# Rescheduling of the mixer's norm sums, gate work, head splits, weight splits and softmax combines, with the two chunk-decay products merged into one

A Trainium2 kernel in raw Bass, reviewed for correctness before it was run.

## The reference

~~~python
import math
import jax, jax.numpy as jnp
from jax import lax
import numpy as np
D_MODEL = 1024
BATCH = 1
SEQ = 512
DEPTH = 2
CHUNK = 64
Q_BLOCK = 128
EPS = 1e-6
GLA_WIDTH = D_MODEL // 2
GLA_HEADS = 4
GLA_DK = GLA_WIDTH // 2 // GLA_HEADS
GLA_DV = GLA_WIDTH // GLA_HEADS
GLA_RANK = 16
GLA_TAU = 16.0
DIFF_WIDTH = D_MODEL - GLA_WIDTH
DIFF_HEADS = 4
DIFF_DH = DIFF_WIDTH // DIFF_HEADS // 2
DIFF_DV = 2 * DIFF_DH
D_FF = ((8 * D_MODEL // 3 + 127) // 128) * 128
CONV_W = 3
IN_SPLITS = (GLA_HEADS * GLA_DK, GLA_HEADS * GLA_DK, GLA_WIDTH, GLA_WIDTH, GLA_RANK,
             2 * DIFF_HEADS * DIFF_DH, 2 * DIFF_HEADS * DIFF_DH, DIFF_HEADS * DIFF_DV)
IN_COLS = sum(IN_SPLITS)
kernel_name = "hybrid_gla_diffattn_convffn_chunk_causal"
def rms_norm(x, g):
    xf = x.astype(jnp.float32)
    y = xf * lax.rsqrt(jnp.mean(xf * xf, axis=-1, keepdims=True) + EPS)
    return (y * g.astype(jnp.float32)).astype(x.dtype)
def split_cols(p):
    offs, acc = [], 0
    for s in IN_SPLITS[:-1]:
        acc += s
        offs.append(acc)
    return jnp.split(p, offs, axis=-1)
def gla_mixer(q, k, v, r, gate_low, w_gk_up, b_gk, norm_g):
    B, S, _ = q.shape
    N = S // CHUNK
    f32 = jnp.float32
    log_a = jax.nn.log_sigmoid((gate_low @ w_gk_up + b_gk).astype(f32)) / GLA_TAU
    def heads(t, d):
        return t.reshape(B, N, CHUNK, GLA_HEADS, d).transpose(0, 3, 1, 2, 4).astype(f32)
    qh = heads(q, GLA_DK) * (GLA_DK ** -0.5)
    kh = heads(k, GLA_DK)
    vh = heads(v, GLA_DV)
    la = heads(log_a, GLA_DK)
    cum = jnp.cumsum(la, axis=3)
    total = cum[:, :, :, -1:, :]
    k_dec = kh * jnp.exp(total - cum)
    q_dec = qh * jnp.exp(total)
    a_intra = jnp.einsum('bhncd,bhnsd->bhncs', qh, k_dec)
    o_intra = jnp.einsum('bhncs,bhnse->bhnce', a_intra, vh)
    chunk_kv = jnp.einsum('bhnsd,bhnse->bhnde', k_dec, vh)
    decay = jnp.exp(total[:, :, :, 0, :])
    def step(state, inp):
        d, kv = inp
        return d[..., None] * state + kv, state
    init = jnp.zeros((B, GLA_HEADS, GLA_DK, GLA_DV), f32)
    _, s_prev = lax.scan(step, init, (jnp.moveaxis(decay, 2, 0), jnp.moveaxis(chunk_kv, 2, 0)))
    s_prev = jnp.moveaxis(s_prev, 0, 2)
    o_inter = jnp.einsum('bhncd,bhnde->bhnce', q_dec, s_prev)
    o = (o_intra + o_inter).transpose(0, 2, 3, 1, 4).reshape(B, S, GLA_HEADS, GLA_DV)
    o = rms_norm(o, norm_g).reshape(B, S, GLA_WIDTH)
    return (o * jax.nn.silu(r.astype(f32))).astype(q.dtype)
def diff_mixer(q, k, v, q_norm_g, k_norm_g, lam_q1, lam_k1, lam_q2, lam_k2, sub_g, lambda_init):
    B, S, _ = q.shape
    f32 = jnp.float32
    NB = S // Q_BLOCK
    qh = rms_norm(q.reshape(B, S, DIFF_HEADS, 2, DIFF_DH).astype(f32), q_norm_g) * (DIFF_DH ** -0.5)
    kh = rms_norm(k.reshape(B, S, DIFF_HEADS, 2, DIFF_DH).astype(f32), k_norm_g)
    qh = qh.transpose(0, 2, 3, 1, 4)
    kh = kh.transpose(0, 2, 3, 1, 4)
    vh = v.reshape(B, S, DIFF_HEADS, DIFF_DV).transpose(0, 2, 1, 3).astype(f32)
    lam = (jnp.exp(jnp.sum(lam_q1.astype(f32) * lam_k1.astype(f32)))
           - jnp.exp(jnp.sum(lam_q2.astype(f32) * lam_k2.astype(f32))) + lambda_init)
    qb = qh.reshape(B, DIFF_HEADS, 2, NB, Q_BLOCK, DIFF_DH).transpose(3, 0, 1, 2, 4, 5)
    key_chunk = jnp.arange(S) // CHUNK
    def block(args):
        q_blk, i = args
        s = jnp.einsum('bhjqd,bhjkd->bhjqk', q_blk, kh)
        q_chunk = (i * Q_BLOCK + jnp.arange(Q_BLOCK)) // CHUNK
        mask = key_chunk[None, :] <= q_chunk[:, None]
        p = jax.nn.softmax(jnp.where(mask, s, -jnp.inf), axis=-1)
        a = p[:, :, 0] - lam * p[:, :, 1]
        return jnp.einsum('bhqk,bhke->bhqe', a, vh)
    o = lax.map(block, (qb, jnp.arange(NB)))
    o = o.transpose(1, 0, 3, 2, 4).reshape(B, S, DIFF_HEADS, DIFF_DV)
    o = rms_norm(o, sub_g) * (1.0 - lambda_init)
    return o.reshape(B, S, DIFF_WIDTH).astype(q.dtype)
def conv_ffn(h, w_up, conv_w, conv_b, w_down):
    u = h @ w_up
    C = u.shape[-1]
    u = lax.conv_general_dilated(u, conv_w[:, None, :], window_strides=(1,),
                                 padding=[(CONV_W - 1, 0)],
                                 dimension_numbers=('NWC', 'WIO', 'NWC'),
                                 feature_group_count=C) + conv_b
    gate, val = jnp.split(u, 2, axis=-1)
    return (jax.nn.silu(gate) * val) @ w_down
def setup_inputs(seed: int = 0) -> dict:
    key = jax.random.key(seed)
    ks = jax.random.split(key, 20)
    f32 = jnp.float32
    nrm = lambda k, shape, s: jax.random.normal(k, shape, f32) * s
    res_scale = (2 * DEPTH) ** -0.5
    return {
        "x": jax.random.normal(ks[0], (BATCH, SEQ, D_MODEL), f32),
        "norm1_g": 1.0 + nrm(ks[1], (DEPTH, D_MODEL), 0.02),
        "w_in": nrm(ks[2], (DEPTH, D_MODEL, IN_COLS), D_MODEL ** -0.5),
        "gla_w_gk_up": nrm(ks[3], (DEPTH, GLA_RANK, GLA_HEADS * GLA_DK), GLA_RANK ** -0.5),
        "gla_b_gk": nrm(ks[4], (DEPTH, GLA_HEADS * GLA_DK), 0.1),
        "gla_norm_g": 1.0 + nrm(ks[5], (DEPTH, GLA_DV), 0.02),
        "diff_q_norm_g": 1.0 + nrm(ks[6], (DEPTH, DIFF_DH), 0.02),
        "diff_k_norm_g": 1.0 + nrm(ks[7], (DEPTH, DIFF_DH), 0.02),
        "diff_lam_q1": nrm(ks[8], (DEPTH, DIFF_DH), 0.1),
        "diff_lam_k1": nrm(ks[9], (DEPTH, DIFF_DH), 0.1),
        "diff_lam_q2": nrm(ks[10], (DEPTH, DIFF_DH), 0.1),
        "diff_lam_k2": nrm(ks[11], (DEPTH, DIFF_DH), 0.1),
        "diff_sub_g": 1.0 + nrm(ks[12], (DEPTH, DIFF_DV), 0.02),
        "w_out": nrm(ks[13], (DEPTH, D_MODEL, D_MODEL), D_MODEL ** -0.5 * res_scale),
        "norm2_g": 1.0 + nrm(ks[14], (DEPTH, D_MODEL), 0.02),
        "ffn_w_up": nrm(ks[15], (DEPTH, D_MODEL, 2 * D_FF), D_MODEL ** -0.5),
        "ffn_conv_w": nrm(ks[16], (DEPTH, CONV_W, 2 * D_FF), CONV_W ** -0.5),
        "ffn_conv_b": nrm(ks[17], (DEPTH, 2 * D_FF), 0.02),
        "ffn_w_down": nrm(ks[18], (DEPTH, D_FF, D_MODEL), D_FF ** -0.5 * res_scale),
    }
def reference(x, norm1_g, w_in, gla_w_gk_up, gla_b_gk, gla_norm_g, diff_q_norm_g, diff_k_norm_g,
              diff_lam_q1, diff_lam_k1, diff_lam_q2, diff_lam_k2, diff_sub_g, w_out, norm2_g,
              ffn_w_up, ffn_conv_w, ffn_conv_b, ffn_w_down):
    for l in range(DEPTH):
        lambda_init = 0.8 - 0.6 * math.exp(-0.3 * l)
        h = rms_norm(x, norm1_g[l])
        g_q, g_k, g_v, g_r, g_low, d_q, d_k, d_v = split_cols(h @ w_in[l])
        o_gla = gla_mixer(g_q, g_k, g_v, g_r, g_low, gla_w_gk_up[l], gla_b_gk[l], gla_norm_g[l])
        o_diff = diff_mixer(d_q, d_k, d_v, diff_q_norm_g[l], diff_k_norm_g[l],
                            diff_lam_q1[l], diff_lam_k1[l], diff_lam_q2[l], diff_lam_k2[l],
                            diff_sub_g[l], lambda_init)
        x = x + jnp.concatenate([o_gla, o_diff], axis=-1) @ w_out[l]
        h2 = rms_norm(x, norm2_g[l])
        x = x + conv_ffn(h2, ffn_w_up[l], ffn_conv_w[l], ffn_conv_b[l], ffn_w_down[l])
    return x
_drawn_inputs = setup_inputs
def setup_inputs(seed=0):
    import zlib
    import numpy as np
    out = dict(_drawn_inputs(seed))
    spreads = {}
    factors = {'norm1_g': 3.041,
     'gla_b_gk': 4.268,
     'gla_norm_g': 8.0,
     'diff_q_norm_g': 7.536,
     'diff_k_norm_g': 7.431,
     'diff_lam_q1': 4.458,
     'diff_lam_q2': 3.177,
     'diff_lam_k2': 4.015,
     'diff_sub_g': 21.966,
     'norm2_g': 4.877,
     'ffn_conv_b': 4.993}
    for name, (base, spread) in spreads.items():
        noise = np.random.default_rng([zlib.crc32(name.encode()), seed]).standard_normal(out[name].shape)
        drawn = base * np.exp(spread * noise) if base else spread * noise
        out[name] = __import__('jax').numpy.asarray(drawn.astype(out[name].dtype))
    for name, factor in factors.items():
        out[name] = (out[name] * factor).astype(out[name].dtype)
    return out
~~~

## The kernel before

This version passed the check below.

Parts that the change does not touch are left out, as marked.

~~~python
from contextlib import ExitStack
import concourse.bass as bass
import numpy as np
from concourse import mybir
F32 = mybir.dt.float32
F32R = mybir.dt.float32r
ALU = mybir.AluOpType
ACT = mybir.ActivationFunctionType
AX_X = mybir.AxisListType.X
P = 128
D = 1024
T = 512
L = 2
CHUNK = 64
EPS = 1e-6
KT = D // P
TT = T // P
NC = T // CHUNK
H = 4
DK = 64
DV = 128
DH = 64
RANK = 16
TAU = 16.0
FF = 2816
FT = FF // P
IN_SPLITS = (H * DK, H * DK, H * DV, H * DV, RANK, 2 * H * DH, 2 * H * DH, H * DV)
AHEAD = 3
RAW = 2
SLOTS = 4
DOWN_BLOCKS = (8, 8, 6)
NEG = -1.0e30
MIXER_UNITS = [("dv", 0), ("dv", 1), ("dv", 2), ("dv", 3), ("q", 0), ("k", 0), ("q", 1), ("k", 1),
               ("q", 2), ("k", 2), ("gk", 0), ("gk", 1), ("gv", 0), ("gv", 1), ("gv", 2), ("gv", 3),
               ("q", 3), ("k", 3), ("gq", 0), ("gq", 1), ("r", 0), ("r", 1), ("r", 2), ("r", 3)]
U_OUT = len(MIXER_UNITS)
U_UP = U_OUT + KT
U_DOWN = U_UP + 2 * FT
UNITS = U_DOWN + 3 * KT
assert UNITS % SLOTS == 0 and U_OUT % SLOTS == 0 and U_UP % SLOTS == 0 and U_DOWN % SLOTS == 0
UNIT_OF = {x: u for u, x in enumerate(MIXER_UNITS)}
PARTS = [[(0, 0), (1, 128)], [(2, 0)], [(3, 0)]]
STEPS = [(h, part) for h in range(H) for part in range(len(PARTS))]
def mid(u):
    return 2 * u
def end(u):
    return 2 * u + 1
PLACES = 2 * U_OUT
SCORES = [mid(u) for u in (7, 8, 9, 10, 11, 12, 13, 14, 15, 19, 20, 21)]
TRANSPOSES = [place + 3 for place in SCORES[:-1]] + [mid(22)]
VALUES = [place + 4 for place in SCORES[:-1]] + [end(22)]
GLA_OUT = [mid(19), end(19), mid(20), end(20)]
SUMS = [("q0", mid(5)), ("k0", mid(6)), ("q1", mid(7)), ("k1", mid(8)), ("q2", mid(9)), ("k2", mid(10)),
        ("d0", mid(12)), ("d1", end(15)), ("q3", mid(17)), ("d2", end(17)), ("k3", mid(18)), ("g0", end(19)),
        ("g1", mid(20)), ("g2", end(20)), ("g3", mid(21)), ("d3", mid(23))]
SUM_OF = {name: e for e, (name, _) in enumerate(SUMS)}
OTHERS = {end(0): [("ss", 0), ("rtok", 0)], end(11): [("low", 0)], end(13): [("z", 0), ("z", 1)],
          end(14): [("suf", 0), ("suf", 1)], end(15): [("dec", 0), ("dec", 1)],
          **{mid(16) + c: [("kv", 2 * c), ("kv", 2 * c + 1)] for c in range(NC // 2)}}
OUT_ORDER = ["d0", "d1", "d2", "g0", "g1", "d3", "g2", "g3"]
HEAD_SPLIT = {mid(12): "d0", end(15): "d1", end(17): "d2", mid(23): "d3"}
OUT_TILE = {**{f"g{h}": h for h in range(H)}, **{f"d{h}": H + h for h in range(H)}}
def small_items(place):
    items = [("T", t) for t, at in enumerate(TRANSPOSES) if at == place]
    items += [("values", t) for t, at in enumerate(VALUES) if at == place]
    items += [("sum", e) for e, (_, at) in enumerate(SUMS) if at == place]
    items += OTHERS.get(place, [])
    items += [("go", h) for h, at in enumerate(GLA_OUT) if at == place]
    return items + [("scores", t) for t, at in enumerate(SCORES) if at == place]
BANK_LAG = {"dv": 0.7, "gk": 0.7, "gv": 0.7, "q": 0.4, "k": 0.4, "gq": 0.4, "r": 0.4, "sum": 1.2, "low": 0.4, "z": 1.2,
            "suf": 0.6, "dec": 0.6, "kv": 0.4, "go": 0.6}
def share_banks():
    uses = []
    for u, (kind, n) in enumerate(MIXER_UNITS):
        if kind in ("dv", "gk", "gv"):
            if n % 2 == 0:
                uses += [((kind, n), end(u - 1), end(u + 1)), ((kind, n + 1), end(u - 1), end(u + 1))]
        else:
            uses.append(((kind, n), end(u - 1), end(u)))
        uses += [(x, at, at) for at in (mid(u), end(u)) for x in small_items(at)
                 if x[0] in ("low", "z", "sum", "suf", "dec", "kv", "go")]
    free_at = [-4.0, -3.0, -2.0, -1.0]
    banks, before, last_in = {}, {}, [None] * 4
# ... lines 84 to 89 left out
BANK_OF, USE_BEFORE, LAST_IN = share_banks()
C_N1 = 0
C_N2 = C_N1 + (L + 1) * KT
C_CONV = C_N2 + L * KT
C_GG = C_CONV + L * 4 * 2 * FT
C_SUB = C_GG + L
C_QG = C_SUB + L
C_KG = C_QG + L
C_LAMQ = C_KG + L
C_LAMK = C_LAMQ + 2 * L
N_PARAMS = C_LAMK + 2 * L
C_IDENT, C_BLOCKS, C_LATER = 0, P, 2 * P
C_HALVES = 3 * P
C_EPS = C_HALVES + 2
C_LAMINIT = C_EPS + 1
C_ONEMINUS = C_LAMINIT + L
N_CONSTS = C_ONEMINUS + L
def trunk(nc, x_in, units, low_in, gk_up_in, params_in, consts_in, out):
    with ExitStack() as ctx:
# ... lines 109 to 181 left out
        bank = [ctx.enter_context(nc.psum_tensor(f"bank{b}", [P, T], F32)) for b in range(4)]
        sc_ps = ctx.enter_context(nc.psum_tensor("sc_ps", [P, 2, T], F32))
        t_ps = ctx.enter_context(nc.psum_tensor("t_ps", [P, T], F32))
        o_ps = ctx.enter_context(nc.psum_tensor("o_ps", [P, T], F32))
        class Count:
            def __init__(self, name, each):
                self.sem, self.each = ctx.enter_context(nc.semaphore(name)), each
            def by(self, layer, k):
                return layer * self.each + k
        def sem(name):
            return ctx.enter_context(nc.semaphore(name))
# ... lines 193 to 210 left out
        layer_ready = Count("layer_ready", 4)
        v_ready = Count("v_ready", 2 * TT)
        gk_ready = Count("gk_ready", TT)
        gv_ready = Count("gv_ready", 2 * TT)
        qk_raw = Count("qk_raw", 2 * H)
        qk_ready = Count("qk_ready", 2 * H)
# ... lines 217 to 237 left out
        probs_ready = Count("probs_ready", n_steps)
        rec_ready = Count("rec_ready", n_steps)
        lam_scaled = Count("lam_scaled", n_steps)
        a_half = Count("a_half", n_steps)
        a_ready = Count("a_ready", n_steps)
        transposed = Count("transposed", n_steps)
        aT_ready = Count("aT_ready", n_steps)
        pv_done = Count("pv_done", n_steps)
        low_done = Count("low_done", 1)
        low_ready = Count("low_ready", 1)
        z_done = Count("z_done", 2)
        z_abs = Count("z_abs", 2)
        z_exp = Count("z_exp", 2)
        z_log = Count("z_log", 2)
        la_ready = Count("la_ready", 2)
        suffix_done = Count("suffix_done", 2)
        kd_ready = Count("kd_ready", 2)
        k_decayed = Count("k_decayed", 2)
        decay_done = Count("decay_done", 2)
        decay_ready = Count("decay_ready", 2)
        kv_done = Count("kv_done", NC)
        state_ready = Count("state_ready", NC)
        go_done = Count("go_done", H)
        pads_zeroed = Count("pads_zeroed", 1)
        u_ready = Count("u_ready", 2 * FT)
        tap2_done = Count("tap2_done", 2 * FT)
        tap1_done = Count("tap1_done", 2 * FT)
        conv_done = Count("conv_done", 2 * FT)
        gate_ready = Count("gate_ready", FT)
        product_ready = Count("product_ready", FT)
        act_hi_ready = Count("act_hi_ready", FT)
        act_lo_ready = Count("act_lo_ready", FT)
        qk_sums = [e for e, (name, _) in enumerate(SUMS) if name[0] in "qk"]
        o_sums = [e for e, (name, _) in enumerate(SUMS) if name[0] in "dg"]
        def given_back(use):
            kind, n = use
            return {
                "dv": lambda: (v_ready, TT * (n // 2) + 2 * (n % 2) + 2), "gk": lambda: (gk_ready, 2 * n + 2),
                "gv": lambda: (gv_ready, TT * (n // 2) + 2 * (n % 2) + 2),
                "q": lambda: (qk_raw, 2 * n + 1), "k": lambda: (qk_raw, 2 * n + 2),
                "gq": lambda: (gq_ready, n + 1), "r": lambda: (rg_ready, n + 1),
                "low": lambda: (low_ready, 1),
                "z": lambda: (la_ready, n + 1), "suf": lambda: (kd_ready, n + 1),
                "dec": lambda: (decay_ready, n + 1), "kv": lambda: (state_ready, n + 1),
                "sum": lambda: (newton_product, qk_sums.index(n) + 1) if n in qk_sums else (ln_done, n + 1),
                "go": lambda: (o_copied, RS_USED[SUM_OF[f"g{n}"]][1]),
            }[kind]()
        RS_USED = {**{e: (qk_ready, k + 1) for k, e in enumerate(qk_sums)},
# ... lines 286 to 293 left out
        def take_two(layer, use):
# ... lines 295 to 299 left out
            nc.tensor.wait_ge(a.sem, a.by(layer, k))
        def bank_of(use):
            return bank[BANK_OF[use]]
        def head_slot(name):
# ... lines 304 to 358 left out
        def _(act):
            def activate(*args, **kw):
                return nc.scalar.activation(*args, **kw)
            def split_hi(layer, u0, s):
# ... lines 363 to 365 left out
                if not (isinstance(layer, int) and layer * UNITS + u0 + s < SLOTS):
                    act.wait_ge(unit_done.sem, unit_done.by(layer, u0 + (s - SLOTS + 1)))
                activate(w_hi[:, slot, :], raw[:, slot % RAW, :], ACT.Copy).then_inc(hi_ready.sem, 1)
            def normed_tile(layer, k, m, g_col):
                act.wait_ge(acc_added.sem, acc_added.by(layer, k))
                activate(h_hi[:, m, :], x[:, m, :], ACT.Copy, scale=params[:, bass.ds(g_col, 1)]).then_inc(h_hi_ready.sem, 1)
                activate(sqx[:, :], x[:, m, :], ACT.Square).then_inc(sqx_ready.sem, 1)
            def rsqrt_mean(layer, which, dst, src, width):
                act.wait_ge(tokens_summed.sem, tokens_summed.by(layer, which + 1))
                activate(dst, src, ACT.Ln, scale=1.0 / width, bias=eps).then_inc(ln_tokens.sem, 1)
                act.wait_ge(ln_tokens.sem, ln_tokens.by(layer, which + 1))
                activate(dst, dst, ACT.Exp, scale=-0.5).then_inc(r_ready.sem, 1)
            def exp_and_ln():
                nc.scalar.preload_act_table_set("natural_log_exp_and_others")
# ... lines 380 to 391 left out
            act.wait_ge(lam_summed, 1)
            activate(lam_exp[:, :], t_ps[:, 0:2 * L], ACT.Exp).then_inc(lam_exp_ready, 1)
            def square_qk(layer, name):
                e = SUM_OF[name]
                j = 2 * int(name[1]) + (name[0] == "k")
                act.wait_ge(qk_raw.sem, qk_raw.by(layer, j + 1))
                if e >= 2:
                    act.wait_ge(summed.sem, summed.by(layer, e - 1))
                activate(sq[:, e % 2, :], qk[:, j, :], ACT.Square).then_inc(squared.sem, 1)
            def copy_and_square_head(layer, name):
                e, h = SUM_OF[name], int(name[1])
# ... lines 403 to 408 left out
                if e >= 2:
                    act.wait_ge(summed.sem, summed.by(layer, e - 1))
                activate(sq[:, e % 2, :], src[:, :], ACT.Square, scale=scale).then_inc(squared.sem, 1)
                activate(dst, src[:, :], ACT.Copy, scale=scale).then_inc(o_copied.sem, 1)
            def rsqrt_sum(layer, e):
                name = SUMS[e][0]
                width = DH if name[0] in "qk" else DV
                act.wait_ge(summed.sem, summed.by(layer, e + 1))
                if e >= 2:
                    last_use, k = RS_USED[e - 2]
                    act.wait_ge(last_use.sem, last_use.by(layer, k))
                activate(rs[:, e % 2, :], bank_of(("sum", e))[:, :], ACT.Ln, scale=1.0 / width, bias=eps)\
                    .then_inc(ln_done.sem, 1)
                act.wait_ge(ln_done.sem, ln_done.by(layer, e + 1))
                activate(rs[:, e % 2, :], rs[:, e % 2, :], ACT.Exp, scale=-0.5).then_inc(rs_ready.sem, 1)
                if e in qk_sums:
                    k = qk_sums.index(e)
                    act.wait_ge(rs_ready.sem, rs_ready.by(layer, e + 1))
                    if k >= 2:
                        act.wait_ge(qk_ready.sem, qk_ready.by(layer, k - 1))
                    activate(newton[:, k % 2, :], rs[:, e % 2, :], ACT.Square).then_inc(rs_squared.sem, 1)
            def exps(layer, t):
                h, part = STEPS[t]
                act.wait_ge(neg_max_ready.sem, neg_max_ready.by(layer, t + 1))
                if t >= 1:
                    act.wait_ge(a_ready.sem, a_ready.by(layer, t))
                for b, (i, c0) in enumerate(PARTS[part]):
                    n = (i + 1) * P
                    for j in range(2):
                        last = activate(probs[:, j, c0:c0 + n], sc_ps[:, j, c0:c0 + n], ACT.Exp,
                                        bias=neg_mx[:, t % 2, 2 * b + j:2 * b + j + 1], scale=DH ** -0.5,
                                        accum_out=p_sum[:, t % 2, 2 * b + j:2 * b + j + 1])
                last.then_inc(probs_ready.sem, 1)
            def copy_aT(layer, t):
                n = sum(i + 1 for i, _ in PARTS[STEPS[t][1]]) * P
                act.wait_ge(transposed.sem, transposed.by(layer, t + 1))
                if t >= 2:
                    act.wait_ge(pv_done.sem, pv_done.by(layer, t - 1))
                activate(aT[:, t % 2, 0:n], t_ps[:, 0:n], ACT.Copy).then_inc(aT_ready.sem, 1)
            def gate_logs(layer, p):
                tmp = gate_tmp[:, p, :]
                act.wait_ge(z_done.sem, z_done.by(layer, p + 1))
                activate(tmp, bank_of(("z", p))[:, :], ACT.Abs).then_inc(z_abs.sem, 1)
                act.wait_ge(z_abs.sem, z_abs.by(layer, p + 1))
                activate(tmp, tmp, ACT.Exp, scale=-1.0).then_inc(z_exp.sem, 1)
                act.wait_ge(z_exp.sem, z_exp.by(layer, p + 1))
                activate(tmp, tmp, ACT.Ln, bias=one).then_inc(z_log.sem, 1)
            def key_decays(layer, p):
                act.wait_ge(suffix_done.sem, suffix_done.by(layer, p + 1))
                act.wait_ge(la_ready.sem, la_ready.by(layer, p + 1))
                activate(kd_tmp[:, p, :], bank_of(("suf", p))[:, :], ACT.Exp, scale=1.0 / TAU).then_inc(kd_ready.sem, 1)
            def chunk_decays(layer, p):
                act.wait_ge(decay_done.sem, decay_done.by(layer, p + 1))
                activate(decay[:, p, :], bank_of(("dec", p))[:, 0:NC], ACT.Exp, scale=1.0 / TAU)\
                    .then_inc(decay_ready.sem, 1)
            def silu_r(layer, h):
                act.wait_ge(rg_ready.sem, rg_ready.by(layer, h + 1))
                r = act_lo_f32[:, head_slot(f"g{h}"), :]
                activate(r, r, ACT.Silu).then_inc(silu_done.sem, 1)
            def head_hi(layer, name, count, value):
                k = OUT_ORDER.index(name)
                act.wait_ge(count.sem, count.by(layer, value))
                slot = head_slot(name)
                activate(act_hi[:, slot, :], act_lo_f32[:, slot, :], ACT.Copy).then_inc(o_hi_ready.sem, 1)
            with act.Fori(0, L) as layer:
                for place in range(PLACES):
                    items = small_items(place)
                    u = place // 2
                    if place == end(u) and MIXER_UNITS[u][0] in ("q", "k"):
                        square_qk(layer, "%s%d" % MIXER_UNITS[u])
                    for kind, n in items:
                        if kind == "T":
                            copy_aT(layer, n)
                        elif kind == "values" and STEPS[n][1] == len(PARTS) - 1:
                            copy_and_square_head(layer, f"d{STEPS[n][0]}")
                        elif kind == "sum":
                            rsqrt_sum(layer, n)
                        elif kind == "go":
                            copy_and_square_head(layer, f"g{n}")
                        elif kind == "ss":
                            rsqrt_mean(layer, 0, rbc[:, :], o_ps[:, :], D)
                        elif kind == "rtok":
                            rsqrt_mean(layer, 1, rtok[:, :], sc_ps[:, 0, 0:TT], D)
                        elif kind == "z":
                            gate_logs(layer, n)
                        elif kind == "suf":
                            key_decays(layer, n)
                        elif kind == "dec":
                            chunk_decays(layer, n)
                        elif kind == "scores":
                            exps(layer, n)
                    if place == mid(u):
                        split_hi(layer, 0, u + AHEAD)
                    if place in HEAD_SPLIT:
                        head_hi(layer, HEAD_SPLIT[place], o_normed, 1 + o_sums.index(SUM_OF[HEAD_SPLIT[place]]))
                    if place == end(21):
                        silu_r(layer, 0)
                        silu_r(layer, 1)
                        exp_and_ln()
                    if place == mid(22):
                        head_hi(layer, "g0", gated, 1)
                        head_hi(layer, "g1", gated, 2)
                silu_r(layer, 2)
                silu_r(layer, 3)
                head_hi(layer, "g2", gated, 3)
                head_hi(layer, "g3", gated, 4)
                with act.Fori(0, KT // SLOTS) as i:
                    for s in range(SLOTS):
                        split_hi(layer, i * SLOTS + U_OUT, s + AHEAD)
                        act.wait_ge(x_ready.sem, x_ready.by(layer, i * SLOTS + s + 1))
# ... lines 519 to 521 left out
                def up_stage(i, s, first):
# ... lines 523 to 525 left out
                    if not first:
                        act.wait_ge(act_lo_ready.sem, act_lo_ready.by(layer, i * 2 - 2 + s // 2 + 1))
                    activate(c_buf[:, s, :], u_buf[:, s, 2:T + 2], ACT.Identity,
                             scale=params[:, bass.ds(conv_col(2, i, s), 1)],
                             bias=params[:, bass.ds(conv_col(3, i, s), 1)]).then_inc(tap2_done.sem, 1)
                    if s % 2 == 1:
                        act.wait_ge(conv_done.sem, conv_done.by(layer, n))
                        activate(c_buf[:, s - 1, :], c_buf[:, s - 1, :], ACT.Silu).then_inc(gate_ready.sem, 1)
                    elif s > 0 or not first:
                        hi_of_product(i * 2 + (s // 2 - 1), (s - 1) % SLOTS)
                def hi_of_product(j, s):
                    act.wait_ge(product_ready.sem, product_ready.by(layer, j + 1))
                    activate(act_hi[:, j, :], c_buf[:, s, :], ACT.Copy).then_inc(act_hi_ready.sem, 1)
                exp_and_ln()
                rsqrt_mean(layer, 2, rbc[:, :], o_ps[:, :], D)
                nc.scalar.preload_act_table(ACT.Silu)
                for s in range(SLOTS):
                    up_stage(0, s, True)
                with act.Fori(1, 2 * FT // SLOTS) as i:
                    for s in range(SLOTS):
# ... lines 546 to 558 left out
        def _(dve):
# ... lines 560 to 587 left out
            def prepare_layer(layer):
                low = low_raw[:, layer, :]
                nc.vector.tensor_copy(low_hi, low).then_inc(layer_ready.sem, 1)
                nc.vector.tensor_copy(gk_up_now, gk_up[:, layer, :]).then_inc(layer_ready.sem, 1)
                nc.vector.memset(low_t, 1.0).then_inc(layer_ready.sem, 1)
                dve.wait_ge(layer_ready.sem, layer_ready.by(layer, 3))
                tt(low_lo, low, low_hi.bitcast(F32), ALU.subtract).then_inc(layer_ready.sem, 1)
            def leave_psum(layer, u):
                kind, n = MIXER_UNITS[u]
                dve.wait_ge(unit_done.sem, unit_done.by(layer, u + 1))
                if kind in ("dv", "gv", "gk"):
                    if n % 2 == 1:
                        g = n // 2
                        dve.wait_ge(r_ready.sem, r_ready.by(layer, 2))
                        for t in range(TT):
                            src = bank_of((kind, 2 * g + t // 2))[:, t % 2 * 256:t % 2 * 256 + 256]
                            dst, count = {"dv": (vd[:, t, g * 256:g * 256 + 256], v_ready),
                                          "gv": (vg[:, t, g * 256:g * 256 + 256], gv_ready),
                                          "gk": (kg[:, t // 2, t % 2 * 256:t % 2 * 256 + 256], gk_ready)}[kind]
                            nc.vector.tensor_scalar(dst, src, rtok[:, t:t + 1], None, ALU.mult).then_inc(count.sem, 1)
                    return
                dst, count = {"q": (qk[:, 2 * n, :], qk_raw), "k": (qk[:, 2 * n + 1, :], qk_raw),
                              "gq": (gq[:, n % 2, :], gq_ready),
                              "r": (act_lo_f32[:, head_slot(f"g{n}"), :], rg_ready)}[kind]
                dve.wait_ge(r_ready.sem, r_ready.by(layer, 1))
                tt(dst, bank_of((kind, n))[:, :], rbc[:, :], ALU.mult).then_inc(count.sem, 1)
            def maxima(layer, t):
                h, part = STEPS[t]
# ... lines 616 to 628 left out
                nc.vector.tensor_scalar(neg_mx[:, t % 2, 0:n], mx[:, t % 2, 0:n], -DH ** -0.5, None, ALU.mult)\
                    .then_inc(neg_max_ready.sem, 1)
            def combine(layer, t):
                h, part = STEPS[t]
                blocks = PARTS[part]
# ... lines 634 to 649 left out
                for b, (i, c0) in enumerate(blocks):
                    cols = slice(c0, c0 + (i + 1) * P)
                    last = stt(a_buf[:, t % 2, cols], probs[:, 1, cols], p_lam[:, t % 2, b:b + 1],
                               a_buf[:, t % 2, cols], ALU.mult, ALU.add)
                last.then_inc(a_ready.sem, 1)
            def apply_norm(layer, e):
                name = SUMS[e][0]
                h = int(name[1])
                if name[0] in "qk":
                    t, g, count = (qk[:, 2 * h + (name[0] == "k"), :],
                                   params[:, bass.ds(layer + (C_QG if name[0] == "q" else C_KG), 1)], qk_ready)
                elif name[0] == "d":
                    t, g, count = act_lo_f32[:, head_slot(name), :], sub_g[:, bass.ds(layer, 1)], o_normed
                else:
# ... lines 664 to 671 left out
                step = newton[:, (k - 1) % 2, :]
                stt(step, bank_of(("sum", e))[:, :], DH * EPS, step, ALU.add, ALU.mult)\
                    .then_inc(newton_product.sem, 1)
                dve.wait_ge(newton_product.sem, newton_product.by(layer, k))
# ... lines 676 to 678 left out
                dve.wait_ge(newton_factor.sem, newton_factor.by(layer, k))
                tt(t, t, step, ALU.mult).then_inc(count.sem, 1)
            def log_gates(layer, p):
                dve.wait_ge(z_log.sem, z_log.by(layer, p + 1))
                stt(la[:, p, :], bank_of(("z", p))[:, :], 0.0, gate_tmp[:, p, :], ALU.min, ALU.subtract)\
                    .then_inc(la_ready.sem, 1)
            def decay_keys(layer, p):
                dve.wait_ge(kd_ready.sem, kd_ready.by(layer, p + 1))
                dve.wait_ge(gk_ready.sem, gk_ready.by(layer, TT))
                tt(kg[:, p, :], kg[:, p, :], kd_tmp[:, p, :], ALU.mult).then_inc(k_decayed.sem, 1)
            def next_state(layer, c):
                dve.wait_ge(kv_done.sem, kv_done.by(layer, c + 1))
                kv = bank_of(("kv", c))[:, :].rearrange("p (a n) -> p a n", a=2)
                if c == 0:
                    for r in range(2):
                        last = nc.vector.tensor_copy(state[r * DK:(r + 1) * DK, 0, :, :],
                                                     kv[r * DK:(r + 1) * DK, :, r * DV:(r + 1) * DV])
                else:
                    dve.wait_ge(decay_ready.sem, decay_ready.by(layer, 2))
                    dve.wait_ge(state_ready.sem, state_ready.by(layer, c))
                    for r in range(2):
                        rows = slice(r * DK, (r + 1) * DK)
                        for a in range(2):
                            last = stt(state[rows, c, a, :], state[rows, c - 1, a, :], decay[rows, a, c:c + 1],
                                       kv[rows, a, r * DV:(r + 1) * DV], ALU.mult, ALU.add)
                last.then_inc(state_ready.sem, 1)
            def gate_head(layer, h):
                slot = head_slot(f"g{h}")
                dve.wait_ge(silu_done.sem, silu_done.by(layer, h + 1))
                dve.wait_ge(o_normed.sem, o_normed.by(layer, RS_USED[SUM_OF[f"g{h}"]][1]))
                tt(act_lo_f32[:, slot, :], act_lo_f32[:, slot, :], act_hi_f32[:, slot, :], ALU.mult)\
                    .then_inc(gated.sem, 1)
            def head_lo(layer, name):
                slot = head_slot(name)
                dve.wait_ge(o_hi_ready.sem, o_hi_ready.by(layer, OUT_ORDER.index(name) + 1))
                tt(act_lo[:, slot, :], act_lo_f32[:, slot, :], act_hi[:, slot, :].bitcast(F32), ALU.subtract)\
                    .then_inc(o_lo_ready.sem, 1)
            with dve.Fori(0, L) as layer:
                prepare_layer(layer)
                for place in range(PLACES):
                    items = small_items(place)
                    if place % 2 == 1:
                        leave_psum(layer, place // 2)
                    for kind, n in items:
                        if kind == "scores":
                            maxima(layer, n)
                    for kind, n in items:
                        if kind == "sum":
                            apply_norm(layer, n)
                    for kind, n in items:
                        if kind == "scores":
                            combine(layer, n)
                        elif kind == "low":
                            dve.wait_ge(low_done.sem, low_done.by(layer, 1))
                            dve.wait_ge(layer_ready.sem, layer_ready.by(layer, 4))
                            tt(low_t[0:RANK, :], bank_of(("low", 0))[0:RANK, :], rbc[0:RANK, :], ALU.mult)\
                                .then_inc(low_ready.sem, 1)
                        elif kind == "z":
                            log_gates(layer, n)
                        elif kind == "suf":
                            decay_keys(layer, n)
                        elif kind == "kv":
                            next_state(layer, n)
                    if place in HEAD_SPLIT:
                        head_lo(layer, HEAD_SPLIT[place])
                    if place == mid(22):
                        gate_head(layer, 0)
                        gate_head(layer, 1)
                        head_lo(layer, "g0")
                        head_lo(layer, "g1")
                gate_head(layer, 2)
                gate_head(layer, 3)
                head_lo(layer, "g2")
                head_lo(layer, "g3")
                dve.wait_ge(stored, layer * (16 * KT))
                dve.wait_ge(tokens_summed.sem, tokens_summed.by(layer, 2))
# ... lines 755 to 817 left out
        def _(pe):
            def mm(out_, lhsT, rhs, start, stop, **kw):
                return nc.tensor.matmul(out_, lhsT, rhs, start=start, stop=stop, **kw)
            def three(out_, hi, lo, rhs_hi, rhs_lo, start, stop, **kw):
# ... lines 822 to 858 left out
            def sum_tokens(layer, added):
                pe.wait_ge(acc_added.sem, acc_added.by(layer, added))
                mm(o_ps[:, :], ones, acc[:, :], True, True).then_inc(tokens_summed.sem, 1)
            def scores(layer, t):
                h, part = STEPS[t]
                pe.wait_ge(qk_ready.sem, qk_ready.by(layer, 2 * h + 2))
# ... lines 865 to 885 left out
            def values(layer, t):
                h, part = STEPS[t]
                pe.wait_ge(aT_ready.sem, aT_ready.by(layer, t + 1))
                pe.wait_ge(v_ready.sem, v_ready.by(layer, 2 * TT))
                if part == 0:
                    if h == 0:
# ... lines 892 to 901 left out
            def small(layer, kind, n):
                if kind == "ss":
                    pe.wait_ge(ln_tokens.sem, ln_tokens.by(layer, 0))
                    sum_tokens(layer, KT)
                elif kind == "rtok":
                    pe.wait_ge(probs_ready.sem, probs_ready.by(layer, 0))
                    for t in range(TT):
                        last = mm(sc_ps[:, 0, t:t + 1], acc[:, t * P:(t + 1) * P], ones[:, 0:1], True, True)
                    last.then_inc(tokens_summed.sem, 1)
                elif kind == "T":
                    transposes(layer, n)
                elif kind == "values":
                    values(layer, n)
                elif kind == "scores":
                    scores(layer, n)
                elif kind == "sum":
                    b = take_bank(layer, ("sum", n))
                    if n == 0:
                        pe.wait_ge(consts_landed, 48)
                    pe.wait_ge(squared.sem, squared.by(layer, n + 1))
                    m = same_map if SUMS[n][0][0] in "qk" else ones
                    mm(b[:, :], m, sq[:, n % 2, :], True, True).then_inc(summed.sem, 1)
                elif kind == "low":
                    b = take_bank(layer, ("low", 0))
                    pe.wait_ge(layer_ready.sem, layer_ready.by(layer, 4))
                    for k in range(KT):
                        cols = slice(k * RANK, (k + 1) * RANK)
                        last = three(b[0:RANK, :], low_hi[:, cols], low_lo[:, cols], h_hi[:, k, :], h_lo[:, k, :],
                                     k == 0, k == KT - 1)
                    last.then_inc(low_done.sem, 1)
                elif kind == "z":
                    b = take_bank(layer, ("z", n))
                    pe.wait_ge(low_ready.sem, low_ready.by(layer, 1))
                    for t in range(2):
                        tok = (2 * n + t) * P
                        last = mm(b[:, t * 256:(t + 1) * 256], low_t[:, tok:tok + P], gk_up_now, True, True)
                    last.then_inc(z_done.sem, 1)
                elif kind == "suf":
                    b = take_bank(layer, ("suf", n))
                    pe.wait_ge(la_ready.sem, la_ready.by(layer, n + 1))
                    mm(b[:, :], later, la[:, n, :], True, True).then_inc(suffix_done.sem, 1)
                elif kind == "dec":
                    b = take_bank(layer, ("dec", n))
                    pe.wait_ge(la_ready.sem, la_ready.by(layer, 2))
                    for t in range(TT):
                        c0 = t % 2 * 256 + n * P
                        last = mm(b[:, 2 * t:2 * t + 2], la[:, t // 2, c0:c0 + P], halves, True, True)
                    last.then_inc(decay_done.sem, 1)
                elif kind == "kv":
                    b = take_bank(layer, ("kv", n))
                    pe.wait_ge(k_decayed.sem, k_decayed.by(layer, 2))
                    pe.wait_ge(gv_ready.sem, gv_ready.by(layer, 2 * TT))
                    t, rows = n // 2, slice(n % 2 * CHUNK, (n % 2 + 1) * CHUNK)
                    for a in range(2):
                        c0 = t % 2 * 256 + a * P
                        last = mm(b[:, a * 256:(a + 1) * 256], kg[rows, t // 2, c0:c0 + P],
                                  vg[rows, t, a * 256:(a + 1) * 256], True, True)
                    last.then_inc(kv_done.sem, 1)
                elif kind == "go":
                    b = take_bank(layer, ("go", n))
                    pe.wait_ge(state_ready.sem, state_ready.by(layer, NC))
                    pe.wait_ge(gq_ready.sem, gq_ready.by(layer, n // 2 + 1))
                    rows = slice(n % 2 * DK, (n % 2 + 1) * DK)
                    for c in range(NC):
                        cols = slice(c * CHUNK, (c + 1) * CHUNK)
                        last = mm(b[:, cols], state[rows, c, n // 2, :], gq[rows, n // 2, cols], True, True)
                    last.then_inc(go_done.sem, 1)
            def at_place(layer, place):
                for kind, n in small_items(place):
                    small(layer, kind, n)
            pe.wait_ge(lam_prod_ready, 1)
            pe.wait_ge(ones_ready, 1)
            mm(t_ps[:, 0:2 * L], ones, lam_prod[:, :], True, True).then_inc(lam_summed, 1)
            with pe.Fori(0, L) as layer:
                for u in range(U_OUT):
                    if MIXER_UNITS[u][0] in ("dv", "gk", "gv"):
                        token_tiles(layer, u)
                    else:
                        rows_tile(layer, u)
                    at_place(layer, end(u))
                with pe.Fori(0, KT // SLOTS) as i:
                    for s in range(SLOTS):
# ... lines 984 to 1029 left out
def units_of_weights(w_in, w_out, w_up, w_down):
    starts = np.concatenate([[0], np.cumsum(IN_SPLITS)])
    first = dict(zip(("gq", "gk", "gv", "r", "low", "q", "k", "dv"), starts))
    def columns(w, c0):
        return w[:, c0:c0 + P].reshape(-1, P, P).transpose(1, 0, 2).reshape(P, -1)
    units = []
# ... lines 1036 to 1056 left out
def columns_of_params(inputs):
# ... lines 1058 to 1063 left out
    cols += [np.tile(inputs[k].T, (2, 1)) for k in ("diff_q_norm_g", "diff_k_norm_g")]
    cols += [np.pad(inputs[k].T, ((0, P - DH), (0, 0))) for k in ("diff_lam_q1", "diff_lam_q2", "diff_lam_k1", "diff_lam_k2")]
    return np.concatenate(cols, axis=1)
def constants():
# ... lines 1068 to 1070 left out
    cols = [row == col, same, same & (row > col), row // CHUNK == np.arange(2)[None, :],
            np.full((P, 1), EPS), np.tile([init], (P, 1)), np.tile([[1.0 - v for v in init]], (P, 1))]
    return np.concatenate([np.asarray(c, np.float32) for c in cols], axis=1)
def kernel(**inputs):
# ... lines 1075 to 1085 left out
    args = [nc.dram_tensor(k, v.shape, mybir.dt.from_np(v.dtype), kind="ExternalInput").ap() for k, v in arrays.items()]
    args.append(nc.dram_tensor("out_x", (KT, P, T), F32, kind="ExternalOutput").ap())
# ... lines 1088 to 1091 left out
~~~

## The change

The change spreads the small PE jobs over the mixer's projection units so that each finds its inputs ready when PE reaches it. The norm sums, gate matmuls, KV products and output splits move to later or better-spaced places. The two chunk-decay jobs become one bank use, with eight matmuls and one Exp over a `[P, 2, NC]` view. ACT splits weights at the end of a unit rather than its middle, and DVE runs each `combine` one place after its scores, so that DVE does not stall on the exponentials.

~~~diff
--- before.py
+++ after.py
@@ -50,16 +50,16 @@
 TRANSPOSES = [place + 3 for place in SCORES[:-1]] + [mid(22)]
 VALUES = [place + 4 for place in SCORES[:-1]] + [end(22)]
 GLA_OUT = [mid(19), end(19), mid(20), end(20)]
 SUMS = [("q0", mid(5)), ("k0", mid(6)), ("q1", mid(7)), ("k1", mid(8)), ("q2", mid(9)), ("k2", mid(10)),
-        ("d0", mid(12)), ("d1", end(15)), ("q3", mid(17)), ("d2", end(17)), ("k3", mid(18)), ("g0", end(19)),
-        ("g1", mid(20)), ("g2", end(20)), ("g3", mid(21)), ("d3", mid(23))]
+        ("d0", end(12)), ("d1", mid(15)), ("q3", mid(17)), ("k3", mid(18)), ("d2", end(18)), ("g0", mid(20)),
+        ("g1", end(20)), ("g2", mid(21)), ("g3", end(21)), ("d3", mid(23))]
 SUM_OF = {name: e for e, (name, _) in enumerate(SUMS)}
-OTHERS = {end(0): [("ss", 0), ("rtok", 0)], end(11): [("low", 0)], end(13): [("z", 0), ("z", 1)],
-          end(14): [("suf", 0), ("suf", 1)], end(15): [("dec", 0), ("dec", 1)],
-          **{mid(16) + c: [("kv", 2 * c), ("kv", 2 * c + 1)] for c in range(NC // 2)}}
+OTHERS = {end(0): [("ss", 0), ("rtok", 0)], end(11): [("low", 0)], mid(14): [("z", 0), ("z", 1)],
+          end(15): [("suf", 0), ("suf", 1)], mid(16): [("dec", 0)],
+          **{mid(17) + c: [("kv", 2 * c), ("kv", 2 * c + 1)] for c in range(NC // 2)}}
 OUT_ORDER = ["d0", "d1", "d2", "g0", "g1", "d3", "g2", "g3"]
-HEAD_SPLIT = {mid(12): "d0", end(15): "d1", end(17): "d2", mid(23): "d3"}
+HEAD_SPLIT = {mid(13): "d0", end(15): "d1", mid(19): "d2", mid(23): "d3"}
 OUT_TILE = {**{f"g{h}": h for h in range(H)}, **{f"d{h}": H + h for h in range(H)}}
 def small_items(place):
     items = [("T", t) for t, at in enumerate(TRANSPOSES) if at == place]
     items += [("values", t) for t, at in enumerate(VALUES) if at == place]
@@ -252,10 +252,10 @@
         la_ready = Count("la_ready", 2)
         suffix_done = Count("suffix_done", 2)
         kd_ready = Count("kd_ready", 2)
         k_decayed = Count("k_decayed", 2)
-        decay_done = Count("decay_done", 2)
-        decay_ready = Count("decay_ready", 2)
+        decay_done = Count("decay_done", 1)
+        decay_ready = Count("decay_ready", 1)
         kv_done = Count("kv_done", NC)
         state_ready = Count("state_ready", NC)
         go_done = Count("go_done", H)
         pads_zeroed = Count("pads_zeroed", 1)
@@ -456,11 +456,12 @@
             def key_decays(layer, p):
                 act.wait_ge(suffix_done.sem, suffix_done.by(layer, p + 1))
                 act.wait_ge(la_ready.sem, la_ready.by(layer, p + 1))
                 activate(kd_tmp[:, p, :], bank_of(("suf", p))[:, :], ACT.Exp, scale=1.0 / TAU).then_inc(kd_ready.sem, 1)
-            def chunk_decays(layer, p):
-                act.wait_ge(decay_done.sem, decay_done.by(layer, p + 1))
-                activate(decay[:, p, :], bank_of(("dec", p))[:, 0:NC], ACT.Exp, scale=1.0 / TAU)\
+            def chunk_decays(layer):
+                act.wait_ge(decay_done.sem, decay_done.by(layer, 1))
+                activate(decay[:, :, :], bank_of(("dec", 0))[:, 0:2 * NC].rearrange("p (a c) -> p a c", a=2),
+                         ACT.Exp, scale=1.0 / TAU)\
                     .then_inc(decay_ready.sem, 1)
             def silu_r(layer, h):
                 act.wait_ge(rg_ready.sem, rg_ready.by(layer, h + 1))
                 r = act_lo_f32[:, head_slot(f"g{h}"), :]
@@ -493,12 +494,12 @@
                             gate_logs(layer, n)
                         elif kind == "suf":
                             key_decays(layer, n)
                         elif kind == "dec":
-                            chunk_decays(layer, n)
+                            chunk_decays(layer)
                         elif kind == "scores":
                             exps(layer, n)
-                    if place == mid(u):
+                    if place == end(u):
                         split_hi(layer, 0, u + AHEAD)
                     if place in HEAD_SPLIT:
                         head_hi(layer, HEAD_SPLIT[place], o_normed, 1 + o_sums.index(SUM_OF[HEAD_SPLIT[place]]))
                     if place == end(21):
@@ -693,9 +694,9 @@
                     for r in range(2):
                         last = nc.vector.tensor_copy(state[r * DK:(r + 1) * DK, 0, :, :],
                                                      kv[r * DK:(r + 1) * DK, :, r * DV:(r + 1) * DV])
                 else:
-                    dve.wait_ge(decay_ready.sem, decay_ready.by(layer, 2))
+                    dve.wait_ge(decay_ready.sem, decay_ready.by(layer, 1))
                     dve.wait_ge(state_ready.sem, state_ready.by(layer, c))
                     for r in range(2):
                         rows = slice(r * DK, (r + 1) * DK)
                         for a in range(2):
@@ -724,12 +725,14 @@
                             maxima(layer, n)
                     for kind, n in items:
                         if kind == "sum":
                             apply_norm(layer, n)
+                    if place > 0:
+                        for kind, n in small_items(place - 1):
+                            if kind == "scores":
+                                combine(layer, n)
                     for kind, n in items:
-                        if kind == "scores":
-                            combine(layer, n)
-                        elif kind == "low":
+                        if kind == "low":
                             dve.wait_ge(low_done.sem, low_done.by(layer, 1))
                             dve.wait_ge(layer_ready.sem, layer_ready.by(layer, 4))
                             tt(low_t[0:RANK, :], bank_of(("low", 0))[0:RANK, :], rbc[0:RANK, :], ALU.mult)\
                                 .then_inc(low_ready.sem, 1)
@@ -942,11 +945,13 @@
                     mm(b[:, :], later, la[:, n, :], True, True).then_inc(suffix_done.sem, 1)
                 elif kind == "dec":
                     b = take_bank(layer, ("dec", n))
                     pe.wait_ge(la_ready.sem, la_ready.by(layer, 2))
-                    for t in range(TT):
-                        c0 = t % 2 * 256 + n * P
-                        last = mm(b[:, 2 * t:2 * t + 2], la[:, t // 2, c0:c0 + P], halves, True, True)
+                    for p in range(2):
+                        for t in range(TT):
+                            c0 = t % 2 * 256 + p * P
+                            last = mm(b[:, p * NC + 2 * t:p * NC + 2 * t + 2], la[:, t // 2, c0:c0 + P], halves,
+                                      True, True)
                     last.then_inc(decay_done.sem, 1)
                 elif kind == "kv":
                     b = take_bank(layer, ("kv", n))
                     pe.wait_ge(k_decayed.sem, k_decayed.by(layer, 2))
~~~

## The check

The check is the build for the chip, then a run in the instruction-level simulator with its race detector on. The run must end, and the outputs must be finite and agree with the reference within bounds. The ways it can end:

A. it passes
B. a data race: two accesses to the same memory (SBUF, PSUM or DRAM) that nothing orders, a PSUM bank conflict among them
C. a semaphore race: a wait that different increments can meet, or an increment or clear that is not ordered with a wait and can change what the wait sees
D. deadlock or hang: instructions wait on each other for ever, whether the build finds the cycle, the simulator stops, or the run times out
E. NaN or inf turns up in an output or on the way
F. wrong values: finite, but they differ from the reference by more than the check allows
G. a read of memory that was never written or still holds another tile's data, or an access out of bounds
H. the build refuses the kernel: no space, an operand or instruction that the hardware rules do not allow, or a check of the builder such as low-precision accumulation
I. the chip stops the program with an error

## The review, before the run

Places are numbered `mid(u)=2u`, `end(u)=2u+1`.

**Decay merge: safe.** PE writes columns `p * NC + 2 * t` and the next one, so p=0 fills 0..7 and p=1 fills 8..15. ACT reads `0:2 * NC` as (a=2, c=8), which matches `decay[rows, a, c:c + 1]`. `decay_done` and `decay_ready` now count 1 per layer, with one increment each. The waits are `by(layer, 1)`, and `given_back` for `("dec", 0)` gives 1.

**Combine one place later: safe.** Scores are at 14, 16, …, 30, 38, 40, 42, so combines are at 15, …, 31, 39, 41, 43. `exps(t)` needs `a_ready` ≥ t, and combine t-1 comes at least one place earlier. Transposes are at score+3, or 44 for the last one, after combine 11 at 43. No scores fall at 47, so none is dropped.

**`split_hi` at `end(u)`: safe.** Unit u+3 is split there, and PE needs it only after `end(u+2)`.

**Gate chain: safe.** The order is low 23, z 28, suf 31, dec 32, kv 34..37, go 38..41. Each wait points to an earlier place, or to an earlier item of the same place. At 28, ACT runs `gate_logs` before `exps`, and DVE runs `maxima` before `log_gates`, so there is no cycle.

**Silu tables: safe.** The g3 sum at 43 is handled in the items loop, before the `end(21)` silu block.

**Head splits: safe.** d0 is normed at 25 and split at 26; d1 at 30 and 31; d2 at 37 and 38; d3 at 46 and 46. `o_copied` and `o_normed` keep the order d0 d1 d2 g0 g1 g2 g3 d3.

**`sq` and `squared`: the place that deserves the least trust.** PE consumes by position in `SUMS`: `pe.wait_ge(squared.sem, squared.by(layer, n + 1))`, then reads `sq[:, n % 2, :]`. This holds only if ACT squares in `SUMS` order. ACT's squares sit at places that `SUMS` does not control:
- q and k squares run at `end(u)` of their unit: q3 (unit 16) at 33, k3 (unit 17) at 35.
- d squares run when the head's last `values` step falls due. For d2 that is t=8, `VALUES[8]` = 30+4 = 34.

ACT therefore squares q3, d2, k3. The old table numbered q3=8, d2=9, k3=10, which agreed. The new table numbers q3=8, k3=9, d2=10, which does not.

Within one layer the counts are:
- q3's square makes `squared` 9. PE's q3 sum at 34 waits for 9, which is right.
- d2 at 34 has e=10. It waits for `summed` ≥ 9, writes slot 0 and makes `squared` 10.
- k3 at 35 has e=9. It waits for `qk_raw` and `summed` ≥ 8, writes slot 1 and makes `squared` 11.
- PE's k3 sum at 36 waits for `squared` ≥ 10 and reads slot 1. d2's increment already meets that wait.

Nothing else orders k3's ACT write before that PE read. By the lag table, `("sum", 9)` most likely takes the bank k3 itself left. Its give-back is `qk_raw` ≥ 8, the same DVE event that only starts ACT's square. Any other candidate bank was last held by a kv product, whose give-back is DVE's `state_ready`; that does not depend on ACT's place 35 either. Unit 18's `hi_ready` comes from ACT's `end(15)`. q3's `newton_product` depends on ACT only up to place 34. The kv jobs at 36 come after the sum.

So ACT's write to `sq[:, 1, :]` and PE's matmul read of it are unordered. If PE wins, it sums d1's old squares: finite but wrong. The detector should report the pair first. All `squared` increments come from ACT in order, so the semaphore itself does not race. No deadlock follows: d2's sum at 37 waits for 11, which arrives.

The other squares agree with their positions: d0 at 22, d1 at 28, g0..g3 at 38..41, d3 at 45.

A 0.05, B 0.84, C 0.03, D 0.03, E 0.01, F 0.03, G 0.005, H 0.005, I 0.00

Forecast: B.

## The result

The version failed with a data race.

~~~text
RaceCondition: Single-core race (core 0)
WRITE(sq_71) without proper synchronization with prior op READ(sq_71) which is PE instruction #830, but this WRITE is only synchronized with PE instructions through #813.
Prior Instruction I-4102 :  PE Matmult wait:S[squared]>=R[PE_tmp_4099] out=[dt.float32@bank0_set:[[512, 128], [1, 512]]] in=[dt.float32@sq_71_set+512:[[1024, 128], [1, 512]], dt.float32@consts_79_set+128:[[391, 128], [1, 128]]] start_tensor_calc=True stop_tensor_calc=True tile_size=(128, 128) tile_position=(0, 0)  update:S[summed]++1
Current Instruction I-856 : ACT Activation wait:S[summed]>=R[Activation_tmp_790] out=[dt.float32@sq_71_set+512:[[1024, 128], [1, 512]]] in=[dt.float32@qk_64_set+3584:[[4096, 128], [1, 512]], 0, 1, 0] func=ActivationFunctionType.Square  update:S[squared]++1
~~~

## The repair

A later version passed the same check. Against the failing version:

~~~diff
--- before.py
+++ after.py
@@ -45,26 +45,26 @@
     return 2 * u
 def end(u):
     return 2 * u + 1
 PLACES = 2 * U_OUT
 SCORES = [mid(u) for u in (7, 8, 9, 10, 11, 12, 13, 14, 15, 19, 20, 21)]
 TRANSPOSES = [place + 3 for place in SCORES[:-1]] + [mid(22)]
 VALUES = [place + 4 for place in SCORES[:-1]] + [end(22)]
 GLA_OUT = [mid(19), end(19), mid(20), end(20)]
 SUMS = [("q0", mid(5)), ("k0", mid(6)), ("q1", mid(7)), ("k1", mid(8)), ("q2", mid(9)), ("k2", mid(10)),
-        ("d0", end(12)), ("d1", mid(15)), ("q3", mid(17)), ("k3", mid(18)), ("d2", end(18)), ("g0", mid(20)),
+        ("d0", end(12)), ("d1", mid(15)), ("q3", mid(17)), ("d2", end(17)), ("k3", mid(18)), ("g0", mid(20)),
         ("g1", end(20)), ("g2", mid(21)), ("g3", end(21)), ("d3", mid(23))]
 SUM_OF = {name: e for e, (name, _) in enumerate(SUMS)}
 OTHERS = {end(0): [("ss", 0), ("rtok", 0)], end(11): [("low", 0)], mid(14): [("z", 0), ("z", 1)],
           end(15): [("suf", 0), ("suf", 1)], mid(16): [("dec", 0)],
           **{mid(17) + c: [("kv", 2 * c), ("kv", 2 * c + 1)] for c in range(NC // 2)}}
 OUT_ORDER = ["d0", "d1", "d2", "g0", "g1", "d3", "g2", "g3"]
-HEAD_SPLIT = {mid(13): "d0", end(15): "d1", mid(19): "d2", mid(23): "d3"}
+HEAD_SPLIT = {mid(13): "d0", end(15): "d1", end(18): "d2", mid(23): "d3"}
 OUT_TILE = {**{f"g{h}": h for h in range(H)}, **{f"d{h}": H + h for h in range(H)}}
 def small_items(place):
     items = [("T", t) for t, at in enumerate(TRANSPOSES) if at == place]
     items += [("values", t) for t, at in enumerate(VALUES) if at == place]
     items += [("sum", e) for e, (_, at) in enumerate(SUMS) if at == place]
     items += OTHERS.get(place, [])
     items += [("go", h) for h, at in enumerate(GLA_OUT) if at == place]
     return items + [("scores", t) for t, at in enumerate(SCORES) if at == place]
 BANK_LAG = {"dv": 0.7, "gk": 0.7, "gv": 0.7, "q": 0.4, "k": 0.4, "gq": 0.4, "r": 0.4, "sum": 1.2, "low": 0.4, "z": 1.2,
~~~

## Which parts matter

Each of these was run through the same check:

- only the part of the repair at lines 54 to 54 (from `("d0", end(12)), ("d1", mid(15)), ("q3", mid(17)), ("k3", mid(18)), ("`) of the failing version: passed the check
- only the part of the repair at lines 61 to 61 (from `HEAD_SPLIT = {mid(13): "d0", end(15): "d1", mid(19): "d2", mid(23): "d`) of the failing version: failed with a data race, as before

## Why

**The fault.** The `sq` buffer has two slots, and `SUMS` gives each norm sum a number `e`. ACT writes `sq[:, e % 2, :]` and adds one to `squared`. PE waits with `pe.wait_ge(squared.sem, squared.by(layer, n + 1))` and reads `sq[:, n % 2, :]`. The count says how many squares exist, not whose they are. The scheme therefore needs ACT to produce squares in the order of `SUMS`.

ACT's order is set elsewhere. `square_qk` runs at the end of the projection unit: q3 is unit 16, place 33, and k3 is unit 17, place 35. `copy_and_square_head` for d2 runs with the last values step of head 2, t = 8, at `VALUES[8]` = 30 + 4 = 34. ACT's order is q3, d2, k3.

The change rewrote the table as `("q3", mid(17)), ("k3", mid(18)), ("d2", end(18))`. That numbers q3 = 8, k3 = 9, d2 = 10. The old table had d2 = 9 and k3 = 10, which agreed with ACT.

**The order of events, counted within a layer.**
- ACT squares q3, and `squared` is 9. PE's q3 sum makes `summed` 9.
- ACT squares d2 with e = 10. It waits for `summed` 9, writes slot 0 and makes `squared` 10.
- PE's k3 sum, n = 9, waits for `squared` 10. d2's increment satisfies it, and PE reads slot 1, which still holds d1's squares (e = 7).
- ACT squares k3 with e = 9. It waits for `summed` only up to 8, which is d1's sum, and writes slot 1.

**The message.** The current instruction reads `qk_64_set+3584`. 3584 / 512 = 7 = 2·3 + 1, so it is k3's square, and `sq_71_set+512` is slot 1. The prior matmul reads slot 1 against `consts_79_set+128`, which is `C_BLOCKS`, so it is a q or k sum with an odd number: k0, k1, k2 or k3. The first three precede d1's sum on PE, so `summed` 8 covers them. The read at #830 is therefore k3's own sum, executed before the square it was meant to read. The checker reports the write as unordered after that read.

**The repair.** Line 54 puts `("d2", end(17))` back before `("k3", mid(18))`. Now q3 = 8, d2 = 9 and k3 = 10, as ACT produces them. d2 waits for d1's sum, writes slot 1 and makes `squared` 10, and PE's d2 sum waits for 10. k3 waits for `summed` 9, writes slot 0 and makes `squared` 11, and PE's k3 sum waits for 11. Each of these reads now waits for its own square, and each of these writes waits for the last read of its slot. This is a cure, not a silencing. That line alone passed the check.

Line 61 moves the d2 head split from `mid(19)` to `end(18)`. Alone it failed with a data race as before, and line 54 passed without it, so it is not needed for the cure. The merged decay, the later `combine`, the moved `split_hi` and the other moved sums all remain in the passing version.

**Not settled.** The message does not say in which layer the pair was caught. The lines that share out the banks are left out, so the previous holder of bank0 is unknown. Whether the values would have missed the bounds with the detector off was not run.

## On a chip

Yes, whenever PE runs the k3 sum before ACT has finished squaring k3. PE then sums d1's old squares, in whole or in part, and head 3's keys get a wrong but finite norm factor; nothing in the kernel shown would report it. This rests on the code's waits and on the Trainium skill's "Trainium Architecture — The Big Picture", which says engines run in parallel and that unsynchronised access to the same memory is a real hazard; how often the bad order would occur on a chip was not run.

## The review in hindsight

The forecast was right, and so was the cause. The deciding step was setting the table's numbering beside the places where ACT really squares: "ACT therefore squares q3, d2, k3." The next step put numbers on it: PE's k3 sum waits for `squared` ≥ 10, and "d2's increment already meets that wait." The tool's operands, `qk_64_set+3584` and `sq_71_set+512`, are the k3 square and slot 1 that the review named. The detector met the pair in the order "If PE wins", as a write after a read.

The review also looked for an accidental ordering through the bank's give-back, `hi_ready` and `newton_product` before calling the pair unordered. The part about which bank the sum takes could only be estimated, since the body of `share_banks` is left out, and the review said "most likely". The tool names bank0 but not its previous holder, so that detail stays unconfirmed. The conclusion did not depend on it, because each candidate it listed came out free of ACT's place 35.

Its verdict that the head splits were safe fits the runs: the version repaired at line 54 alone keeps them as they were and passed.

## What to carry to other kernels

When one semaphore counts items from a producer and the consumer picks its item and slot by position in a table, the table's order must equal the order in which the producer issues. After any change of a schedule table, list the producer's real places, sort them, and compare them with the table's numbering entry by entry. A wait whose number is right can still be met by another item's increment, and the slot's real writer may then be unordered with the reader.
